# A change to a kernel

A Trainium2 kernel in Tile. Each change is traced through the code before it is run; then its result is given, and at the end why.

## The inputs

From the reference program:

~~~python
D_MODEL = 1024
BATCH = 1
SEQ = 128
DEPTH = 2
DEC_BATCH = 1
DEC_SEQ = 1024
PAST_LEN = 128
GRID_W = 64
N_EVEN = (DEPTH + 1) // 2
N_ODD = DEPTH // 2
HEAD_DIM = 64
ATTN_WIDTH = D_MODEL // 2
N_Q_HEADS = ATTN_WIDTH // HEAD_DIM
N_KV_HEADS = N_Q_HEADS // 4
Q_PER_KV = N_Q_HEADS // N_KV_HEADS
KV_WIDTH = N_KV_HEADS * HEAD_DIM
CONV_WIDTH = D_MODEL - ATTN_WIDTH
WINDOW = 128
BLOCK = 128
ROPE_BASE = 10000.0
ROPE_FREQS = HEAD_DIM // 4
ATTN_SCALE = HEAD_DIM ** -0.5
NEG = -1e30
POOL_WIDTH = D_MODEL
POOL_SIZES = (2, 4, 8, 16)
N_POOL_GROUPS = len(POOL_SIZES)
POOL_GROUP = POOL_WIDTH // N_POOL_GROUPS
EPS = 1e-6
EVEN_SIZES = (CONV_WIDTH, CONV_WIDTH, CONV_WIDTH, CONV_WIDTH, ATTN_WIDTH, KV_WIDTH, KV_WIDTH, ATTN_WIDTH)
EVEN_IN = sum(EVEN_SIZES)
EVEN_SPLITS = tuple(int(s) for s in np.cumsum(EVEN_SIZES)[:-1])
ODD_IN = 2 * POOL_WIDTH
kernel_name = "hybrid_diffusion_prefix_conv_swa_pool_step"
_first_inputs = setup_inputs
_narrow_inputs = setup_inputs
~~~

The reference program's inputs, by name, type and shape:

~~~text
x_prompt: float32 [1, 128, 1024]
x_sample: float32 [1, 1024, 1024]
cache_k: float32 [1, 1, 128, 2, 64]
cache_v: float32 [1, 1, 128, 2, 64]
c: float32 [1, 1024]
c_ctx: float32 [1024]
ada_w_e: float32 [1, 1024, 3072]
ada_b_e: float32 [1, 3072]
norm_g_e: float32 [1, 1024]
w_in_e: float32 [1, 1024, 3328]
conv_w: float32 [1, 3, 512]
conv_b: float32 [1, 512]
q_norm_g: float32 [1, 64]
k_norm_g: float32 [1, 64]
sink: float32 [1, 8]
w_out_e: float32 [1, 1024, 1024]
ada_w_o: float32 [1, 1024, 3072]
ada_b_o: float32 [1, 3072]
norm_g_o: float32 [1, 1024]
w_in_o: float32 [1, 1024, 2048]
pool_w: float32 [1, 4, 256, 256]
pool_scale: float32 [1, 1024]
w_out_o: float32 [1, 1024, 1024]
~~~

## The kernel

This version passes the check below. Parts that the changes do not touch are left out, as marked.

~~~python
from contextlib import ExitStack
import numpy as np
import concourse.bass as bass
import concourse.tile as tile
from concourse import mybir
from concourse._compat import with_exitstack
F32 = mybir.dt.float32
F32R = mybir.dt.float32r
AF = mybir.ActivationFunctionType
ALU = mybir.AluOpType
AX = mybir.AxisListType
PSUM = bass.MemoryType.PSUM
DRAM = bass.MemoryType.DRAM
P = 128
D = 1024
KT = D // P
NT = 9
CH = 384
NCH = 3
TOK = NT * P
NB = 8
EPS = 1e-6
NEG = -1e30
R_BE, R_GE, R_BO, R_GO, R_CW, R_CB, R_PS, R_END = 0, 24, 32, 56, 64, 76, 80, 88
U0, U1, UW = 8, 152, 1184
def f32(ap):
    return ap.bitcast(F32)
class Clock:
    def __init__(self):
        self.t, self.q, self.every = 0, {}, []
    def later(self, k, fn):
        self.q.setdefault(self.t + k, []).append(fn)
    def at(self, t, fn):
        self.q.setdefault(t, []).append(fn)
    def tick(self):
        self.t += 1
        for fn in self.q.pop(self.t, ()):
            fn()
        for fn in self.every:
            fn(self.t)
    def drain(self):
        while self.q:
            self.tick()
@with_exitstack
def trunk(ctx, tc, i, o):
    nc = tc.nc
    ctx.enter_context(tc.manual_schedule())
    S = ctx.enter_context(tc.tile_pool(name="S", bufs=1))
    ps = ctx.enter_context(tc.tile_pool(name="ps", bufs=1, space=PSUM))
    dram = ctx.enter_context(tc.tile_pool(name="dram", bufs=1, space=DRAM))
    V, A, T, G, Q = nc.vector, nc.scalar, nc.tensor, nc.gpsimd, nc.sync
    ck = Clock()
    later, tick = ck.later, ck.tick
    def acc(n=512):
        return ps.tile([P, n], F32, tag="acc", bufs=2, name="acc")
    def ptr(shape, dt=F32):
        return ps.tile(shape, dt, tag="tr", bufs=3, name="tr")
    def psc(n=512):
        return ps.tile([P, n], F32, tag="sc", bufs=2, name="sc")
    def po():
        return ps.tile([P, 512], F32, tag="o", bufs=1, name="po")
    def tt():
        return S.tile([P, 1024], F32, tag="t", bufs=2, name="t")
    def raw():
        return S.tile([P, 1024], F32, tag="raw", bufs=2, name="raw")
    def half_tile():
        return S.tile([P, 512], F32, tag="sg", bufs=2, name="sg")
    def wide():
        return S.tile([P, TOK], F32, tag="wide", bufs=1, name="wide")
    def split(hi, lo, src, eng=V):
        A.copy(hi, src)
        eng.tensor_tensor(out=lo, in0=src, in1=f32(hi), op=ALU.subtract)
    ident = S.tile([P, P], F32, name="ident")
    identr = S.tile([P, P], F32R, name="identr")
    ones2 = S.tile([P, 2], F32, name="ones2")
    onesr = S.tile([P, 2], F32R, name="onesr")
    mask = S.tile([P, 768], F32, name="mask")
    Lp = tc.tile_pool(name="L0", bufs=1, side="left")
    L = Lp.__enter__()
    rows = L.tile([P, P], F32, name="rows")
    crow = L.tile([16, P], F32, name="crow")
    colT = S.tile([P, R_END], F32, name="colT")
    bp1 = L.tile([P, 8], F32, name="bp1")
    gains = S.tile([P, 2, 64], F32, name="gains")
    sinkb = S.tile([P, 8], F32, name="sinkb")
    nsink = S.tile([P, 8], F32, name="nsink")
    epsc = S.tile([P, 1], F32, name="epsc")
    sc2 = S.tile([P, 2, KT], F32, name="sc2")
    c4 = L.tile([P, KT, 4], F32R, name="c4")
    ss = S.tile([P, 16], F32, name="ss")
    rstd = S.tile([P, 16], F32, name="rstd")
    sh_e = L.tile([P, KT, 2], F32, name="sh_e")
    s1_e = L.tile([P, KT, 2], F32, name="s1_e")
    sh_o = S.tile([P, KT, 2], F32, name="sh_o")
    s1_o = S.tile([P, KT, 2], F32, name="s1_o")
# ... lines 96 to 98 left out
    def load_rows(dst, r0, src):
        Q.dma_start(out=dst[r0:r0 + src.shape[0], :], in_=src)
    def vec(name):
        return i[name].rearrange("a (k p) -> (a k) p", p=P)
    load_rows(crow, 0, i["c_ctx"].rearrange("(k p) -> k p", p=P))
    load_rows(crow, 8, vec("c"))
    Q.dma_start(out=ident, in_=i["k_ident"])
    xs_dram, xp_dram = i["x_sample"][0], i["x_prompt"][0]
    def x_rows(src_p, src_s, t):
        return src_p if t == 0 else src_s[(t - 1) * P:t * P, :]
    def rsqrt(r, sq, scale, n, eng=G):
        m = S.tile([P, 10], F32, tag="nm_", bufs=2, name="nm_")[:, :n]
        eng.tensor_scalar(out=m, in0=sq, scalar1=scale, scalar2=EPS, op0=ALU.mult, op1=ALU.add)
        A.activation(r, sq, AF.Sqrt, scale=scale, bias=epsc)
        V.reciprocal(out=r, in_=r)
        eng.tensor_tensor(out=m, in0=m, in1=r, op=ALU.mult)
        eng.tensor_tensor(out=m, in0=m, in1=r, op=ALU.mult)
        eng.tensor_scalar(out=m, in0=m, scalar1=-0.5, scalar2=1.5, op0=ALU.mult, op1=ALU.add)
        eng.tensor_tensor(out=r, in0=r, in1=m, op=ALU.mult)
    def preload(fn):
        A.activation(ss[:, 15:16], epsc, fn)
    class Stream:
        def __init__(self, srcs, eng=G):
            self.eng = eng
            self.srcs, self.n_f, self.n_s, self.raws, self.w = srcs, 0, 0, {}, {}
            self.limit = len(srcs)
        def fetch(self, upto):
            while self.n_f < min(upto, self.limit):
                r = raw()
                src = self.srcs[self.n_f]
                v = r.rearrange("p (a b) -> p a b", a=src.shape[1])
                Q.dma_start(out=v, in_=src)
                self.raws[self.n_f] = v
                self.n_f += 1
        def split(self, upto, pieces=1, home=None, eng=None):
            while self.n_s < min(upto, self.limit):
                self.fetch(self.n_s + 1)
                r = self.raws.pop(self.n_s)
                pool, th, tl, bufs = home or (S, "hi", "lo", 2)
                wh = pool.tile(list(r.shape), F32R, tag=th, bufs=bufs, name="wh")
                wl = pool.tile(list(r.shape), F32R, tag=tl, bufs=bufs, name="wl")
                n = KT // pieces
                for k in range(0, KT, n):
                    split(wh[:, k:k + n], wl[:, k:k + n], r[:, k:k + n], eng or self.eng)
                self.w[self.n_s] = (wh, wl)
                self.n_s += 1
                self.fetch(self.n_s + 2)
        def start(self, k):
            self.split(k + 1)
            return self.w.pop(k)
    def wsrc(w, c0, n=P):
        return w[:, c0:c0 + n].rearrange("(k p) c -> p k c", p=P)
    def mm3(p, kt, lh, ll, rh, rl, first, last):
        T.matmul(p, lh, rh, start=first, stop=False)
        T.matmul(p, lh, rl, start=False, stop=False)
        T.matmul(p, ll, rh, start=False, stop=last)
    def zchunk(w, c, hh, hl, done):
        wh, wl = w
        p = acc(CH)
        sl = slice(c * CH, (c + 1) * CH)
        for kt in range(KT):
            mm3(p, kt, wh[:, kt, :], wl[:, kt, :], hh[:, kt, sl], hl[:, kt, sl], kt == 0, kt == KT - 1)
            if kt == KT - 1:
                later(2, lambda: done(c, p))
            if kt % 2 == 1:
                tick()
    def ztile(st, job, hh, hl, done, chunks=range(NCH)):
        w = st.start(job)
        later(3, lambda: st.split(job + 2))
        for c in chunks:
            zchunk(w, c, hh, hl, done)
    win = i["w_in_e"][0]
    C_BG, C_CG, C_XS, C_GA, C_Q, C_GB = 0, 512, 1024, 1536, 2048, 2816
    even_jobs = [("cg", 0), ("xs", 0), ("bg", 0)] + [("ga", j) for j in range(4)]
    even_jobs += [(part, j) for j in range(1, 4) for part in ("bg", "cg", "xs")] + [("gb", j) for j in range(4)]
    c0_of = {"bg": C_BG, "cg": C_CG, "xs": C_XS, "ga": C_GA, "gb": C_GB}
    st_e = Stream([wsrc(win, c0_of[part] + j * P) for part, j in even_jobs])
    X0 = S.tile([P, 4, 1024], F32, tag="y", bufs=2, name="X0")
    X1 = S.tile([P, 4, 1024], F32, tag="y", bufs=2, name="X1")
    X8 = tt()
    xt = [X0[:, k] for k in range(4)] + [X1[:, k] for k in range(4)] + [X8]
    hh = S.tile([P, KT, TOK], F32R, tag="hh", bufs=1, name="hh")
    hl = S.tile([P, KT, TOK], F32R, tag="hl", bufs=1, name="hl")
    wae = i["ada_w_e"][0]
    araw = {}
    def ada_load(kt):
        araw[kt] = L.tile([P, 2 * D], F32, tag="ar", bufs=3, name="ar")
        Q.dma_start(out=araw[kt], in_=wae[kt * P:(kt + 1) * P, 0:2 * D])
    def x_load(c):
        for t in range(3 * c, 3 * c + 3):
            Q.dma_start(out=xt[t], in_=x_rows(xp_dram, xs_dram, t))
    small = [(R_BE, vec("ada_b_e")), (R_GE, vec("norm_g_e")), (R_BO, vec("ada_b_o")), (R_GO, vec("norm_g_o")),
             (R_CW, i["conv_w"].rearrange("a w (k p) -> (a w k) p", p=P)), (R_CB, vec("conv_b")), (R_PS, vec("pool_scale"))]
    def small_load():
        if small:
            load_rows(rows, *small.pop(0))
# ... lines 195 to 207 left out
    def small_cols():
        pr = po()
        T.transpose(pr[:, :R_END], rows[:R_END, :], ident[:R_END, :R_END])
        V.tensor_copy(colT, pr[:, :R_END])
        V.tensor_scalar(out=bp1, in0=colT[:, R_BE + 8:R_BE + 16], scalar1=1.0, scalar2=None, op0=ALU.add)
    junk = tt()
    def square(t):
        A.activation(junk, xt[t], AF.Square, accum_out=ss[:, t:t + 1])
    def inv_rms(c, eng=G):
        t0 = 3 * c
        rsqrt(rstd[:, t0:t0 + 3], ss[:, t0:t0 + 3], 1.0 / D, 3, eng)
    def normed(t, act=False):
        if act:
            A.activation(xt[t], xt[t], AF.Copy, scale=rstd[:, t:t + 1])
        else:
            V.tensor_scalar(out=xt[t], in0=xt[t], scalar1=rstd[:, t:t + 1], scalar2=0.0, op0=ALU.mult, op1=ALU.add)
    ah, al = {}, {}
    def ada_split(kt):
        r = araw.pop(kt)
        for k in range(2):
            h_, l_ = (L.tile([P, D], F32R, tag=tag, bufs=3, name=tag) for tag in ("ah", "al"))
            n = D if kt < KT - 1 else 512
            for a in range(0, D, n):
                split(h_[:, a:a + n], l_[:, a:a + n], r[:, k * D + a:k * D + a + n], V)
            ah[kt, k], al[kt, k] = h_, l_
    pa = [acc(), acc(), psc(), psc()]
    def ada_mm(kt):
        for k in range(2):
            parts = [ah.pop((kt, k)), al.pop((kt, k))]
            jobs = [(c, n) for n in range(2) for c in range(2)] if kt < KT - 1 else [(c, n) for c in range(2) for n in range(2)]
            for c, n in jobs:
                T.matmul(pa[2 * k + c][:4, :], c4[:, kt, :], parts[n][:, c * 512:(c + 1) * 512],
                         start=(kt == 0 and n == 0), stop=(kt == KT - 1 and n == 1))
    def ada_cols():
        r = L.tile([4, 2 * D], F32, tag="ar", bufs=3, name="row")
# ... lines 243 to 251 left out
        m = L.tile([P, 2 * KT, 2], F32, name="m")
# ... lines 253 to 258 left out
    def x_T(c, kt):
        p = ptr([P, 3, P])
        for k in range(3):
            T.transpose(p[:, k, :], xt[3 * c + k][:, kt * P:(kt + 1) * P], ident)
        xps[c, kt] = p.rearrange("p a b -> p (a b)")
    xT0 = L.tile([P, KT, CH], F32, name="xT0")
    def keep(kt):
        p = xps.pop((0, kt))
        if kt % 2:
            V.tensor_copy(xT0[:, kt, :], p)
        else:
            A.copy(xT0[:, kt, :], p)
    hts = {}
    def modulate(c, kt):
        p = xT0[:, kt, :] if c == 0 else xps.pop((c, kt))
        ht = hts[c, kt] = L.tile([P, CH], F32, tag="ht", bufs=3, name="ht")
        for lo, hi, cond in (((0, P, 0), (P, CH, 1)) if c == 0 else ((0, CH, 1),)):
            s_, b_ = s1_e[:, kt, cond:cond + 1], sh_e[:, kt, cond:cond + 1]
            if c == 0 or kt % 2:
                V.tensor_scalar(out=ht[:, lo:hi], in0=p[:, lo:hi], scalar1=s_, scalar2=b_, op0=ALU.mult, op1=ALU.add)
            else:
                A.activation(ht[:, lo:hi], p[:, lo:hi], AF.Identity, scale=s_, bias=b_)
    def h_split(c, kt):
        cs = slice(c * CH, (c + 1) * CH)
        split(hh[:, kt, cs], hl[:, kt, cs], hts.pop((c, kt)), G if c else V)
# ... lines 284 to 313 left out
    def first_done(c):
        for n, fn in enumerate((conv_cg, conv_xs)):
            fn(0, c, a0[c][n])
    def first_tiles():
# ... lines 318 to 327 left out
        for n, (c, kt) in enumerate(order_0):
            if kt == 0:
                get = psc if c == 1 else acc
                a0[c] = [get(CH), get(CH)]
            sl = slice(c * CH, (c + 1) * CH)
            for z, (wh, wl) in zip(a0[c], w01):
                mm3(z, kt, wh[:, kt, :], wl[:, kt, :], hh[:, kt, sl], hl[:, kt, sl], kt == 0, kt == KT - 1)
            if kt == KT - 1:
                later(2, lambda c=c: first_done(c))
            if n + 3 < len(order_0) and order_0[n + 3][0] > 0:
                x_T(*order_0[n + 3])
            if n + 1 < len(order_0):
                h_split(*order_0[n + 1])
            if n + 2 < len(order_0):
                modulate(*order_0[n + 2])
            for f in extra.get(n, ()):
                f()
            tick()
    cv = {}
    def cs_(c):
        return slice(c * CH, (c + 1) * CH)
    def conv_cg(j, c, z):
        if c == 0:
            cv["p"] = wide()
        A.copy(cv["p"][:, cs_(c)], z)
# ... lines 353 to 358 left out
        def taps():
            for s0, s1 in ((0, P), (P, TOK)):
                for k, w in ((-1, w0_), (1, w2_)):
                    a, b = max(lo, s0, s0 - k), min(hi, s1, s1 - k)
                    if a < b:
                        V.scalar_tensor_tensor(out=d[:, a - lo:b - lo], in0=p[:, a + k:b + k], scalar=w, in1=d[:, a - lo:b - lo], op0=ALU.mult, op1=ALU.add)
            if j > 0:
                V.tensor_tensor(out=y[:, lo:hi], in0=y[:, lo:hi], in1=d, op=ALU.mult)
        later(1, taps)
    def conv_xs(j, c, z):
        p = cv["p"]
        V.tensor_tensor(out=p[:, cs_(c)], in0=z, in1=p[:, cs_(c)], op=ALU.mult)
        if c == NCH - 1:
            for k in range(NCH):
                later(1 + (3 if j < 3 else 1) * k, lambda k=k: conv_piece(j, k))
    def conv_bg(j, c, z):
        V.tensor_tensor(out=yc[:, j, cs_(c)], in0=z, in1=yc[:, j, cs_(c)], op=ALU.mult)
    def conv_ga(j, c, z):
        if j > 0:
            A.activation(yc[:, j, cs_(c)], z, AF.Silu)
            return
        sg = half_tile()[:, :CH]
        A.activation(sg, z, AF.Silu)
        V.tensor_tensor(out=yc[:, j, cs_(c)], in0=yc[:, j, cs_(c)], in1=sg, op=ALU.mult)
    first_tiles()
    Lp.__exit__(None, None, None)
    Q.dma_start(out=mask, in_=i["k_mask"])
    Q.dma_start(out=gains[:, 0, :], in_=i["q_norm_g"].to_broadcast([P, 64]))
    Q.dma_start(out=gains[:, 1, :], in_=i["k_norm_g"].to_broadcast([P, 64]))
    Q.dma_start(out=sinkb, in_=i["sink"].to_broadcast([P, 8]))
    V.tensor_scalar(out=nsink, in0=sinkb, scalar1=-1.0, scalar2=None, op0=ALU.mult)
    class AdaSums:
        def __init__(self, groups, get, bufs, get_s, rows, get_b, apart):
            self.get, self.bufs, self.get_s, self.rows, self.loads, self.steps, self.aw = get, bufs, get_s, rows, [], [], {}
            self.get_b, self.b = get_b, {}
            for n, (src, third, half, bias, dst) in enumerate(groups):
# ... lines 395 to 408 left out
        def fetch(self, upto):
            while self.n_l < min(upto, len(self.loads)):
                n, kt, src = self.loads[self.n_l]
                w = self.get().rearrange("p (r c) -> p r c", c=512)
                Q.dma_start(out=w, in_=src)
                for r in range(self.rows):
                    self.aw[n, kt + r] = w[:, r]
                self.n_l += 1
        def accum(self, n, kt):
            self.fetch((n * KT + kt) // self.rows + 1)
            w = self.aw.pop((n, kt))
            if kt == 0:
                self.p = [psc(), psc()]
            for cond in range(2):
                c = sc2[:, cond, kt:kt + 1]
                if kt == 0:
                    V.tensor_scalar(out=self.p[cond], in0=w, scalar1=c, scalar2=None, op0=ALU.mult)
                else:
                    V.scalar_tensor_tensor(out=self.p[cond], in0=w, scalar=c, in1=self.p[cond], op0=ALU.mult, op1=ALU.add)
            self.fetch((n * KT + kt + 1) // self.rows + self.bufs)
        def bias(self, n, src):
            self.s = {}
            if src is not None:
                self.b[n] = self.get_b()
                Q.dma_start(out=self.b[n][:1, :], in_=src)
        def prep(self, n, cond):
            self.s[n, cond] = self.get_s()
            split(self.s[n, cond][:, 0, :], self.s[n, cond][:, 1, :], self.p[cond])
        def fin(self, n, cond, half, dst):
            p = ptr([P, 512])
            s = self.s.pop((n, cond))
            for k in range(2):
                T.matmul(p[:2, :], onesr, s[:, k, :], start=(k == 0), stop=(k == 1))
            r = half_tile()
            if n not in self.b:
                A.copy(r[:1, :], p[:1, :])
            else:
                V.tensor_tensor(out=r[:1, :], in0=p[:1, :], in1=self.b[n][:1, :], op=ALU.add)
            Q.dma_start(out=dst[cond:cond + 1, half * 512:(half + 1) * 512], in_=r[:1, :])
        def hold(self):
            self.bufs = 0
        def move(self, get, bufs):
            self.get = get
            self.hold()
            while self.aw:
                self.pump()
            self.bufs = bufs
        def pump(self):
            if self.steps:
                self.steps.pop(0)()
    sums = {k: dram.tile([2, D], F32, name="sum_" + k) for k in ("gate_e", "sh", "sc", "gate_o")}
    Lp = tc.tile_pool(name="L1", bufs=1, side="left")
    L = Lp.__enter__()
    Ap = tc.tile_pool(name="A1", bufs=1, side="right")
    ada_pool = Ap.__enter__()
    Rp = tc.tile_pool(name="R1", bufs=1, side="right")
    R = Rp.__enter__()
    def aw_in(pool, tag, bufs):
        return lambda: pool.tile([P, 512], F32, tag=tag, bufs=bufs, name="aw")
    L1 = tc.tile_pool(name="L1w", bufs=1, side="left")
    ada = AdaSums([(wae, 2, h, i["ada_b_e"], sums["gate_e"]) for h in range(2)]
                  + [(i["ada_w_o"][0], th, h, None, sums[k]) for th, k in ((0, "sh"), (1, "sc")) for h in range(2)],
                  None, 5, lambda: ada_pool.tile([P, 2, 512], F32R, tag="as", bufs=2, name="as"), 1, None, True)
    wq_h = R.tile([P, KT, 512], F32R, name="wq_h")
    wq_l = R.tile([P, KT, 512], F32R, name="wq_l")
    wkv_h = L.tile([P, KT, 256], F32R, name="wkv_h")
    wkv_l = L.tile([P, KT, 256], F32R, name="wkv_l")
    Lw = L1.__enter__()
    ada.get, ada.get_b = aw_in(Lw, "aw", 5), lambda: Lw.tile([P, 512], F32, tag="b", bufs=1, name="b")
    yc = S.tile([P, 4, TOK], F32, tag="y", bufs=2, name="yc")
    qo = S.tile([P, NT, 4, P], F32, tag="y", bufs=2, name="qo")
    def load_cols(src, dst_h, dst_l, k0, nk, wait, eng=G):
        r = tt()
        v = r.rearrange("p (a b) -> p a b", a=nk)
        Q.dma_start(out=v, in_=src[k0 * P:(k0 + nk) * P, :].rearrange("(k p) c -> p k c", p=P))
        later(wait, lambda: split(dst_h[:, k0:k0 + nk, :], dst_l[:, k0:k0 + nk, :], v, eng))
    def out_gate(ft, c, z, batched):
        y = qo[:, 3 * c:3 * c + 3, ft, :]
        def fin(y, sg):
            A.activation(sg, sg if batched else z, AF.Silu)
            V.tensor_tensor(out=y, in0=y, in1=sg.rearrange("p (a b) -> p a b", b=P), op=ALU.mult)
        if not batched:
            fin(y, half_tile()[:, :CH])
            return
# ... lines 493 to 496 left out
        if c == NCH - 1:
            later(1, lambda: fin(qo[:, :, ft, :], p))
    conv_parts = {"cg": conv_cg, "xs": conv_xs, "bg": conv_bg, "ga": conv_ga}
    def even_tile(n, batched=False):
        part, j = even_jobs[n]
        if part == "gb":
            ztile(st_e, n, hh, hl, lambda c, z: out_gate(j, c, z, batched))
        else:
            ztile(st_e, n, hh, hl, lambda c, z: conv_parts[part](j, c, z))
    pace = [3, (0, 1)]
    def pump_ada(t):
        if t % pace[0] in pace[1]:
            ada.pump()
    ck.every.append(pump_ada)
    qkv_loads = [(win[:, C_Q:C_Q + 512], wq_h, wq_l, 2 * k, 2) for k in range(4)]
    qkv_loads += [(win[:, C_Q + 512:C_Q + 768], wkv_h, wkv_l, 4 * k, 4) for k in range(2)]
# ... lines 513 to 522 left out
    L1 = tc.tile_pool(name="L1k", bufs=1, side="left")
    Lk = L1.__enter__()
    kn = Lk.tile([P, NT, P], F32, name="kn")
    vn = Lk.tile([P, NT, P], F32, name="vn")
    box = {}
    def load_rope():
        box["rope"] = S.tile([P, 2, NB, 64], F32, tag="wide", bufs=1, name="rope")
        Q.dma_start(out=box["rope"], in_=i["k_rope"])
    later(4, load_rope)
    def heads(ap):
        return ap.rearrange("p (h d) -> p h d", d=64)
    def qkv_tile(t):
        pq, pk = acc(), ptr([P, 256])
        sl = slice(t * P, (t + 1) * P)
        s10 = S.tile([P, 10], F32, tag="s10", bufs=2, name="s10")
        r10 = S.tile([P, 10], F32, tag="r10", bufs=2, name="r10")
        qn = Lk.tile([P, 640], F32, tag="qn", bufs=1, name="qn")
        q3 = heads(qn)
        qdst = qo[:, t].rearrange("p a b -> p (a b)")
        def e0():
            box["sq"] = tt()
            A.activation(box["sq"][:, 0:512], pq, AF.Square)
            V.tensor_tensor(out=q3[:, 0:8], in0=heads(pq), in1=gains[:, 0:1, :].to_broadcast([P, 8, 64]), op=ALU.mult)
        def e1():
            sq = box["sq"]
            A.activation(sq[:, 512:640], pk[:, 0:128], AF.Square)
            V.tensor_tensor(out=q3[:, 8:10], in0=heads(pk[:, 0:128]), in1=gains[:, 1:2, :].to_broadcast([P, 2, 64]), op=ALU.mult)
            A.copy(vn[:, t, :], pk[:, 128:256])
            V.reduce_sum(s10, heads(sq[:, :640]), axis=AX.X)
            rsqrt(r10, s10, 1.0 / 64, 10)
# ... lines 553 to 596 left out
    kds = []
    def kd_tile(get, srcs):
        kd = get().rearrange("p (b g e d) -> p b g e d", g=2, e=2, d=64)
        for b, src in srcs:
            for g in range(2):
                for e in range(2):
                    Q.dma_start(out=kd[:, b:b + src.shape[1], g, e, :], in_=src[:, :, g * 64:(g + 1) * 64])
        kds.append(kd)
    KD_AT = {0: lambda: kd_tile(half_tile, ((0, kn[:, 0:1, :]), (1, i["cache_k"][0].rearrange("b t h d -> t b (h d)")))),
             4: lambda: kd_tile(raw, ((0, kn[:, 1:5, :]),)), 7: lambda: kd_tile(raw, ((0, kn[:, 5:8, :]),))}
    def first_beside():
        st_e.limit = 8
        st_e.split(8)
    for t in range(NT):
        if t == 7:
            assert not ada.steps, len(ada.steps)
            ck.every.remove(pump_ada)
            while ada.steps:
                ada.pump()
            later(1, first_beside)
        qkv_tile(t)
    cols_o = S.tile([P, 2, 2, KT], F32, name="cols_o")
    def odd_cols():
        for n, key in enumerate(("sh", "sc")):
            for cond in range(2):
                Q.dma_start(out=cols_o[:, n, cond, :], in_=sums[key][cond].rearrange("(k p) -> p k", p=P))
    def odd_mod():
        sv, cvw = (cols_o[:, n].rearrange("p a k -> p k a") for n in range(2))
        bc = lambda r: colT[:, r:r + 8].unsqueeze(2).to_broadcast([P, KT, 2])
        V.tensor_tensor(out=sh_o, in0=sv, in1=bc(R_BO), op=ALU.add)
        V.tensor_tensor(out=s1_o, in0=cvw, in1=bc(R_BO + 8), op=ALU.add)
        V.scalar_tensor_tensor(out=s1_o, in0=s1_o, scalar=1.0, in1=bc(R_GO), op0=ALU.add, op1=ALU.mult)
# ... lines 629 to 632 left out
    Rp = tc.tile_pool(name="R2", bufs=1, side="right")
    R = Rp.__enter__()
    kT = [R.tile([P, 2, 12 * P], F32R, name=f"kT{s}") for s in range(2)]
    vt = R.tile([P, 2, 10, 2, 64], F32R, name="vt")
    kvc = half_tile()
    vc = kvc[:, 0:128]
    Q.dma_start(out=vc, in_=i["cache_v"][0, 0].rearrange("t h d -> t (h d)"))
    C_POS, P_POS = (2, 5, 8), 11
    def col_of(b):
        return b + b // 2
    def cols(s, c0):
        return kT[s][:, :, c0 * P:(c0 + 1) * P]
    def v_split(v0, nb, src):
        dst = vt[:, :, v0:v0 + nb]
        split(dst[:, :, :, 0, :], dst[:, :, :, 1, :], src.rearrange("p b (g d) -> p g b d", g=2))
# ... lines 648 to 652 left out
        def place():
            split(cols(0, P_POS), cols(1, P_POS), p[:, 0])
            split(cols(0, C_POS[0]), cols(1, C_POS[0]), p[:, 1])
            for c in C_POS[1:]:
                A.copy(cols(0, c), f32(cols(0, C_POS[0])))
                V.tensor_copy(cols(1, c), f32(cols(1, C_POS[0])))
            v_split(9, 1, vn[:, 0:1, :])
            v_split(8, 1, vc.unsqueeze(1))
        later(1, place)
    def kv_half(half, g):
        p = ptr([P, 4, P])
        for b in range(4):
            T.transpose(p[:, b, :], kds[1 + half][:, b, g].rearrange("p a b -> p (a b)"), ident)
        def place():
            dst = [k[:, g, 6 * half * P:6 * (half + 1) * P].rearrange("p (a b) -> p a b", a=2)[:, :, 0:2 * P] for k in kT]
            split(*dst, p.rearrange("p (a c) b -> p a (c b)", a=2))
            if g == 1:
                v_split(4 * half, 4, vn[:, 1 + 4 * half:5 + 4 * half, :])
        later(1, place)
# ... lines 672 to 674 left out
    at = {}
    def segs(t):
        if t == 0:
            return P_POS, 1, [9], 256
        n = t - 1
        if n == 0:
            return 0, 3, [0, 1, 8], 384
        if n == NB - 1:
            return 8, 3, [8, n - 1, n], 0
        c0 = col_of(n - 1)
        order = [8 if c in C_POS else c - c // 3 for c in range(c0, c0 + 4)]
        return c0, 4, order, 128
    def nkeys(u):
        return segs(u[0])[1]
    def blocks(u):
        return segs(u[0])[2]
    ab = {}
    def att_bufs():
        ab["qT"] = S.tile([P, 2, 512], F32R, tag="t", bufs=2, name="qTb")
        ab["qd"] = S.tile([P, 2, 4, 2, 64], F32R, tag="t", bufs=2, name="qdb")
    def att_qd(u):
        t, g = u
        qd = ab["qd"][:, units.index(u) % 2]
        src = heads(qo[:, t, 2 * g:2 * g + 2, :].rearrange("p a b -> p (a b)"))
        split(qd[:, :, 0, :], qd[:, :, 1, :], src, G)
    def att_qT(u):
        p = ptr([P, 4, P], F32R)
        for h in range(4):
            T.transpose(p[:, h, :], ab["qd"][:, units.index(u) % 2, h].rearrange("p a b -> p (a b)"), identr)
        at[u, "pq"] = p
    def att_qc(u):
        qT = ab["qT"][:, units.index(u) % 2, :]
        A.copy(qT, f32(at.pop((u, "pq")).rearrange("p a b -> p (a b)")))
        at[u, "qT"] = qT
        for k in ("mx", "nm", "es", "dn"):
            at[u, k] = S.tile([P, 4], F32, tag=k, bufs=4, name=k)
    def att_sc(u, hs):
        t, g = u
        c0, n = segs(t)[:2]
        for h in hs:
            p = psc()
            for s in range(2):
                T.matmul(p[:, :n * P], at[u, "qT"][:, h * P:(h + 1) * P], kT[s][:, g, c0 * P:(c0 + n) * P], start=(s == 0), stop=(s == 1))
            at[u, "ps", h] = p
    def att_max(u, hs):
        t, g = u
        nk = nkeys(u) * P
        m0 = segs(t)[3]
        for h in hs:
            s = L.tile([P, 512], F32, tag="s", bufs=10, name="s")
            at[u, "s", h] = s
            V.tensor_tensor_reduce(out=s[:, :nk], in0=at.pop((u, "ps", h))[:, :nk], in1=mask[:, m0:m0 + nk],
                                   op0=ALU.add, op1=ALU.max, scale=1.0, scalar=-3e38, accum_out=at[u, "mx"][:, h:h + 1])
        hsl, gs = slice(hs[0], hs[-1] + 1), slice(4 * g + hs[0], 4 * g + hs[-1] + 1)
        V.scalar_tensor_tensor(out=at[u, "nm"][:, hsl], in0=at[u, "mx"][:, hsl], scalar=-0.125, in1=nsink[:, gs], op0=ALU.mult, op1=ALU.min)
    def att_exp(u, hs):
        nk = nkeys(u) * P
        for h in hs:
            s = at[u, "s", h][:, :nk]
            A.activation(s, s, AF.Exp, scale=0.125, bias=at[u, "nm"][:, h:h + 1], accum_out=at[u, "dn"][:, h:h + 1])
    def att_es(u):
        g = u[1]
        V.tensor_tensor(out=at[u, "es"], in0=at[u, "nm"], in1=sinkb[:, 4 * g:4 * g + 4], op=ALU.add)
    def att_ee(u):
        A.activation(at[u, "es"], at[u, "es"], AF.Exp)
    def att_den(u):
        V.tensor_tensor(out=at[u, "dn"], in0=at[u, "dn"], in1=at[u, "es"], op=ALU.add)
        V.reciprocal(out=at[u, "dn"], in_=at[u, "dn"])
    def att_p(u):
        nk = nkeys(u) * P
        for h in range(4):
            s = at[u, "s", h][:, :nk]
            G.tensor_scalar(out=s, in0=s, scalar1=at[u, "dn"][:, h:h + 1], scalar2=0.0, op0=ALU.mult, op1=ALU.add)
    def att_pT(u, kk):
        p = ptr([P, 4, P])
        for h in range(4):
            T.transpose(p[:, h, :], at[u, "s", h][:, kk * P:(kk + 1) * P], ident)
        at[u, "pp", kk] = p
    def att_pc(u, kk):
        pT = L.tile([P, 2, 512], F32R, tag="pT", bufs=3, name="pT")
        split(pT[:, 0, :], pT[:, 1, :], at.pop((u, "pp", kk)).rearrange("p a b -> p (a b)"))
        at[u, "pT", kk] = pT
    def att_av(u, kk):
        n = nkeys(u)
        if kk == 0:
            at[u, "o"] = po()
        v = vt[:, u[1], blocks(u)[kk]].rearrange("p a b -> p (a b)")
        pT = at.pop((u, "pT", kk))
        for s in range(2):
            T.matmul(at[u, "o"], v, pT[:, s, :], start=(kk == 0 and s == 0), stop=(kk == n - 1 and s == 1))
    def att_out(u):
        t, g = u
        tmp = L.tile([P, 2, P], F32, tag="om", bufs=1, name="om")
        p4 = at.pop((u, "o")).rearrange("p (f e q) -> p f e q", f=2, e=2)
        dst = qo[:, t, 2 * g:2 * g + 2, :]
        A.copy(tmp[0:64], p4[64:128, :, 0, :])
        A.copy(tmp[64:128], p4[0:64, :, 1, :])
        V.tensor_tensor(out=dst[0:64], in0=p4[0:64, :, 0, :], in1=tmp[0:64], op=ALU.add)
        V.tensor_tensor(out=dst[64:128], in0=p4[64:128, :, 1, :], in1=tmp[64:128], op=ALU.add)
    def plan_unit(u, t0):
        at_ = lambda k, f, *a: ck.at(t0 + k, lambda: f(u, *a))
        at_(0, att_qd)
        at_(3, att_qT)
# ... lines 778 to 794 left out
    def swap_L():
        nonlocal Lp, L
        L1.__exit__(None, None, None)
        Lp.__exit__(None, None, None)
        Lp = tc.tile_pool(name="L2", bufs=1, side="left")
        L = Lp.__enter__()
        att_bufs()
    t0 = ck.t + 10
    ck.at(t0, swap_L)
    def no_limit():
        st_e.limit = len(even_jobs)
        st_e.fetch(9)
# ... lines 807 to 814 left out
    def swap_pools(name):
        nonlocal Lp, Rp, L, R
        Lp.__exit__(None, None, None)
        Rp.__exit__(None, None, None)
        Lp = tc.tile_pool(name="L" + name, bufs=1, side="left")
        L = Lp.__enter__()
        Rp = tc.tile_pool(name="R" + name, bufs=1, side="right")
        R = Rp.__enter__()
    wo = {}
    def plan_wo(src, t0, gap, wait, name):
        def open_():
            swap_pools(name)
            for half, pool in enumerate((L, R)):
                wo[half] = (pool.tile([P, KT, 512], F32R, name=f"woh{half}"), pool.tile([P, KT, 512], F32R, name=f"wol{half}"))
        ck.at(t0, open_)
        for n in range(8):
            half, k = divmod(n, 4)
            ck.at(t0 + gap * n, lambda half=half, k=k: load_cols(src[:, half * 512:(half + 1) * 512], *wo[half], 2 * k, 2, wait, V))
    def ysplit(parts):
        yh = S.tile([P, KT, P], F32R, tag="hi", bufs=2, name="yh")
        yl = S.tile([P, KT, P], F32R, tag="lo", bufs=2, name="yl")
        for k, src in enumerate(parts):
            split(yh[:, 4 * k:4 * k + 4, :], yl[:, 4 * k:4 * k + 4, :], src)
        return yh, yl
    def load_gate(cond, key, dst):
        Q.dma_start(out=dst, in_=sums[key][cond:cond + 1, :].to_broadcast([P, D]))
    def out_phase(src_x, parts, gates, after, tail, n_t=NT, get_x=raw):
        def load_x(t):
            x = get_x()
            Q.dma_start(out=x, in_=src_x(t))
            return x
        nxt = [load_x(0), ysplit(parts(0))]
        for t in range(n_t):
            x, (yh, yl) = nxt
            gate = gates[0 if t == 0 else 1]
            def prefetch(t=t):
                nxt[:] = [load_x(t + 1), ysplit(parts(t + 1))]
            later(4, prefetch if t + 1 < n_t else tail)
            for c0, n in ((0, 512), (512, 512)):
                p = acc(n)
                hs = slice(c0, c0 + n)
                def evac(p=p, hs=hs, x=x, gate=gate, t=t):
                    tm = half_tile()[:, :hs.stop - hs.start]
                    V.tensor_tensor(out=tm, in0=p, in1=gate[:, hs], op=ALU.mult)
                    V.tensor_tensor(out=x[:, hs], in0=x[:, hs], in1=tm, op=ALU.add)
                    after(t, hs, x)
                half, ws = c0 // 512, slice(c0 % 512, c0 % 512 + n)
                for kt in range(KT):
# ... lines 863 to 865 left out
                    if kt % 2 == 1:
                        tick()
    plan_wo(i["w_out_e"][0], max(ck.q) + 1, 4, 5, "3")
    for n in range(17, 20):
        even_tile(n)
    gate_p, gate_s = tt(), S.tile([P, D], F32, tag="wide", bufs=1, name="gate_s")
    load_gate(0, "gate_e", gate_p)
    load_gate(1, "gate_e", gate_s)
    y1d = dram.tile([TOK, D], F32, name="y1d")
    hh2 = S.tile([P, KT, TOK], F32R, tag="hh", bufs=1, name="hh2")
    hl2 = S.tile([P, KT, TOK], F32R, tag="hl", bufs=1, name="hl2")
    def even_after(t, hs, x):
# ... lines 878 to 881 left out
        st = {}
        def norm():
            Q.dma_start(out=y1d[sl, :], in_=x)
            xn = tt()
            A.activation(xn, x, AF.Square, accum_out=ss[:, t:t + 1])
            rsqrt(rstd[:, t:t + 1], ss[:, t:t + 1], 1.0 / D, 1, V)
            V.tensor_scalar(out=xn, in0=x, scalar1=rstd[:, t:t + 1], scalar2=None, op0=ALU.mult)
            st["xn"] = xn
        def trans(q):
            p = ptr([P, 4, P])
            for k in range(4):
                T.transpose(p[:, k, :], st["xn"][:, (4 * q + k) * P:(4 * q + k + 1) * P], ident)
            st[q] = p
        def mod(q):
            if q == 0:
                st["h"] = tt()
            for k in range(4):
                kt = 4 * q + k
                A.activation(st["h"][:, kt * P:(kt + 1) * P], st[q][:, k, :], AF.Identity,
                             scale=s1_o[:, kt, cond:cond + 1], bias=sh_o[:, kt, cond:cond + 1])
        def fin():
            hv = st["h"].rearrange("p (k t) -> p k t", t=P)
            V.tensor_copy(hh2[:, :, sl], hv)
            V.tensor_tensor(out=hl2[:, :, sl], in0=hv, in1=f32(hh2[:, :, sl]), op=ALU.subtract)
# ... lines 906 to 916 left out
    def st_o_first():
        st_o.fetch(1)
        later(3, lambda: st_o.split(1, 2))
    out_phase(lambda t: x_rows(xp_dram, xs_dram, t), lambda t: (yc[:, :, t * P:(t + 1) * P], qo[:, t]), (gate_p, gate_s), even_after, st_o_first)
    swap_pools("4")
    ptab = L.tile([P, 4, 2, 2, 8], F32, name="ptab")
    Q.dma_start(out=ptab, in_=i["k_ptab"])
    ada = AdaSums([(i["ada_w_o"][0], 2, h, i["ada_b_o"], sums["gate_o"]) for h in range(2)], tt, 1,
                  lambda: S.tile([P, 2, 512], F32R, tag="wide", bufs=1, name="as"), 2, half_tile, False)
    zT = [S.tile([P, 4, TOK], F32, tag="y", bufs=2, name=f"zT{k}") for k in range(2)]
    ub = [L.tile([P, UW], F32, name=f"u{k}") for k in range(3)]
# ... lines 928 to 931 left out
    def pool_w_load(gi):
        r = tt()[:, :512].rearrange("p (a b) -> p a b", a=2)
        Q.dma_start(out=r, in_=i["pool_w"][0, gi].rearrange("(k p) c -> p k c", p=P))
        def fin():
            wh = L.tile([P, 2, 256], F32R, tag="pmh", bufs=2, name="pmh")
            wl = L.tile([P, 2, 256], F32R, tag="pml", bufs=2, name="pml")
            split(wh, wl, r)
            pws[gi] = (wh, wl)
        later(6, fin)
    def pool_chain(k):
# ... lines 942 to 946 left out
        def add(step):
            n = UW - (2 << step) + 1
            if step == 0:
                pw["s"] = L.tile([P, UW], F32, tag="pw", bufs=2, name="pw")
                V.tensor_tensor(out=pw["s"][:, 0:n], in0=u[:, 0:n], in1=u[:, 1:n + 1], op=ALU.add)
            else:
                s, d = pw["s"], 1 << step
                V.tensor_tensor(out=s[:, 0:n], in0=s[:, 0:n], in1=s[:, d:n + d], op=ALU.add)
        def mean():
            s = pw["s"]
            for si, (x0, n) in enumerate(((U0 - hw, P), (U1 - hw, D))):
                for e, c0 in ((0, x0), (1, x0 + n - hw)):
                    V.tensor_tensor(out=s[:, c0:c0 + hw], in0=s[:, c0:c0 + hw], in1=ptab[:, gi, si, e, :hw], op=ALU.mult)
            V.scalar_tensor_tensor(out=s[:, a:b], in0=s[:, a:b], scalar=1.0 / w, in1=u[:, U0:U1 + D], op0=ALU.mult, op1=ALU.subtract)
        def fin():
            s = pw["s"]
            dh = R.tile([P, TOK], F32R, tag="dh", bufs=3, name="dh")
            dl = R.tile([P, TOK], F32R, tag="dl", bufs=3, name="dl")
            for dst, src, n in ((0, U0 - hw, P), (P, U1 - hw, D)):
                split(dh[:, dst:dst + n], dl[:, dst:dst + n], s[:, src:src + n])
            dts[k] = (dh, dl)
# ... lines 968 to 972 left out
    def u_done(k, c, z):
        u = ub[k % 3]
        if c == 0:
            A.copy(u[:, U0:U0 + P], z[:, :P])
            A.copy(u[:, U1:U1 + 256], z[:, P:])
        else:
            b = U1 + 256 + (c - 1) * CH
            A.copy(u[:, b:b + CH], z)
        done_u[k] = done_u.get(k, 0) + 1
        if done_u[k] == NCH:
            pool_chain(k)
    def pool_mix(gi):
        wh, wl = pws.pop(gi)
        dd = [dts.pop(2 * gi + e) for e in range(2)]
        for ct in range(2):
            ft = 2 * gi + ct
            cs = slice(ct * P, (ct + 1) * P)
            for c in range(NCH):
                sl = slice(c * CH, (c + 1) * CH)
                p = acc(CH)
                for k2 in range(2):
                    dh, dl = dd[k2]
                    mm3(p, k2, wh[:, k2, cs], wl[:, k2, cs], dh[:, sl], dl[:, sl], k2 == 0, k2 == 1)
                later(2, lambda p=p, ft=ft, sl=sl: A.activation(zT[ft // 4][:, ft % 4, sl], p, AF.Copy, scale=colT[:, R_PS + ft:R_PS + ft + 1]))
                tick()
    def g_done(k, c, z):
        sg = half_tile()[:, :CH]
        A.activation(sg, z, AF.Silu)
        y = zT[k // 4][:, k % 4, c * CH:(c + 1) * CH]
        V.tensor_tensor(out=y, in0=y, in1=sg, op=ALU.mult)
    def pump_odd(t):
        if t % 2 == 0:
            ada.pump()
    td = dram.tile([4, 4, P, 512], F32, name="td")
    wow = i["w_out_o"][0]
    def plan_blocks(t0):
        def open_():
            swap_pools("5")
            for half, pool in enumerate((L, R)):
                wo[half] = (pool.tile([P, KT, 512], F32R, name=f"woh{half}"), pool.tile([P, KT, 512], F32R, name=f"wol{half}"))
        ck.at(t0, open_)
        def unit(j):
            r, sums_ = [], {}
            def load():
                for kt in (j, j + 4):
                    r.append(tt())
                    Q.dma_start(out=r[-1], in_=wow[kt * P:(kt + 1) * P, :])
            def weights(e, half):
                split(wo[half][0][:, j + 4 * e, :], wo[half][1][:, j + 4 * e, :], r[e][:, half * 512:(half + 1) * 512])
            def piece(ti):
                b11, b12, b21, b22 = (r[e][:, h * 512:(h + 1) * 512] for e in range(2) for h in range(2))
                if ti in (0, 2):
                    d = sums_[ti] = L.tile([P, 512], F32, tag="st", bufs=2, name="st")
                else:
                    d = {1: b11, 3: b21}[ti]
                a_, b_ = {0: (b12, b11), 1: (b22, sums_.get(0)), 2: (b22, b12), 3: (b21, b11)}[ti]
                V.tensor_tensor(out=d, in0=a_, in1=b_, op=ALU.subtract)
                Q.dma_start(out=td[ti, j], in_=d)
            load()
            for n, (e, half) in enumerate(((0, 0), (0, 1), (1, 0), (1, 1))):
                later(4 + n, lambda e=e, half=half: weights(e, half))
            for n, ti in enumerate((2, 0, 1, 3)):
                later(8 + 2 * n, lambda ti=ti: piece(ti))
        for j in range(4):
            ck.at(t0 + 1 + 18 * j, lambda j=j: unit(j))
    def odd_out():
        gate_p, gate_s = tt(), S.tile([P, D], F32, tag="wide", bufs=1, name="gate_s")
        load_gate(0, "gate_o", gate_p)
        load_gate(1, "gate_o", gate_s)
        dst = lambda t: x_rows(o["y_prompt"][0], o["y_sample"][0], t)
        blocks = {"11": [w[:, 0:4] for w in wo[0]], "21": [w[:, 4:8] for w in wo[0]], "22": [w[:, 4:8] for w in wo[1]]}
        xs = {}
        def open_blocks():
            ta, tb = (S.tile([P, 8192], F32R, tag=tag, bufs=1, name="tb") for tag in ("hh", "hl"))
            stage = []
            def load(ti, k):
                stage.append(raw())
                Q.dma_start(out=stage[-1].rearrange("p (k c) -> p k c", k=2), in_=td[ti, 2 * k:2 * k + 2].rearrange("k p c -> p k c"))
            def done(t_, k):
                split(t_[:, 0, 2 * k:2 * k + 2], t_[:, 1, 2 * k:2 * k + 2], stage.pop(0).rearrange("p (k c) -> p k c", k=2))
            pieces, at_tick = [], (3, 5, 7, 11, 13, 15, 17, 19)
            for ti in (1, 2, 0, 3):
                t_ = (ta, tb)[ti // 2][:, 4096 * (ti % 2):4096 * (ti % 2 + 1)].rearrange("p (h k c) -> p h k c", h=2, k=4)
                blocks["t%d" % (ti + 1)] = [t_[:, h] for h in range(2)]
                pieces += [(ti, k, t_) for k in range(2)]
            for n, (ti, k, t_) in enumerate(pieces):
                if n < 2:
                    load(ti, k)
                else:
                    later(at_tick[n - 2] + 1, lambda ti=ti, k=k: load(ti, k))
                later(at_tick[n], lambda t_=t_, k=k: done(t_, k))
            for e in range(2):
                later(at_tick[6 + e] + 1, lambda e=e: load_xs(0, e))
        def load_xs(pr, e):
            xs[pr, e] = raw()
            t = 1 + 2 * pr + e
            Q.dma_start(out=xs[pr, e], in_=y1d[t * P:(t + 1) * P, :])
        def y_(t, kh):
            return zT[kh][:, :, t * P:(t + 1) * P]
        n_a = [0]
        def slot():
            n_a[0] += 1
            return S.tile([P, 2, 4, P], F32R, tag=("hi", "lo")[n_a[0] % 2], bufs=2, name="ab")
        flat = lambda ap: ap.rearrange("p a b -> p (a b)")
        sf = {}
        def prep(pr, name):
            t1, t2 = 1 + 2 * pr, 2 + 2 * pr
            s = slot()
            part = mask[:, 0:512].rearrange("p (a b) -> p a b", b=P)
            sub = lambda out, a, b: V.tensor_tensor(out=out, in0=a, in1=b, op=ALU.subtract)
            if name == "p1":
                sf[pr] = [L.tile([P, 4, P], F32, tag="st", bufs=2, name="sf") for k in range(2)]
                G.tensor_tensor(out=sf[pr][0], in0=y_(t2, 0), in1=y_(t2, 1), op=ALU.add)
                G.tensor_tensor(out=sf[pr][1], in0=sf[pr][0], in1=y_(t1, 0), op=ALU.subtract)
                src = y_(t1, 0)
            elif name == "p2":
                src = y_(t1, 1)
            elif name == "p3":
                src = part
                sub(src, y_(t1, 1), sf[pr][1])
            elif name == "p4":
                src = y_(t2, 1)
            elif name == "p5":
                src = sf[pr][0]
            elif name == "p6":
                src = sf[pr][1]
            elif name == "p7":
                src = part
                sub(src, y_(t1, 0), y_(t2, 0))
            split(s[:, 0], s[:, 1], src)
            ready[pr, name] = s
        right = {"p1": "11", "p2": "21", "p3": "22", "p4": "t4", "p5": "t1", "p6": "t2", "p7": "t3"}
        orders = [["p1", "p2", "p3", "p6", "p7", "p5", "p4"]] + [["p1", "p2", "p6", "p7", "p5", "p3", "p4"]] * 3
        seq = [(pr, name) for pr in range(4) for name in orders[pr]]
        ready, tmp, seen = {}, {}, set()
        def out(pr, e, half, c, tm, store=True):
            hs = slice(half * 512, (half + 1) * 512)
            V.tensor_tensor(out=tm, in0=c, in1=gate_s[:, hs], op=ALU.mult)
            def add():
                if (pr, e) not in xs:
                    return later(1, add)
                x = xs[pr, e]
                V.tensor_tensor(out=x[:, hs], in0=x[:, hs], in1=tm, op=ALU.add)
                if store:
                    Q.dma_start(out=dst(1 + 2 * pr + e)[:, hs], in_=x[:, hs])
            add()
        def after(pr, name, p):
            add = lambda out, a, b: V.tensor_tensor(out=out, in0=a, in1=b, op=ALU.add)
            u2, u3 = (tmp[pr, "u"][:, k * 512:(k + 1) * 512] for k in range(2)) if (pr, "u") in tmp else (None, None)
            seen.add((pr, name))
            if name == "p1":
                tmp[pr, "p1"] = half_tile()
                A.copy(tmp[pr, "p1"], p)
            elif name == "p2":
                add(p, p, tmp[pr, "p1"])
                out(pr, 0, 0, p, half_tile())
            elif name == "p6":
                u = tmp[pr, "u"] = tt()
                add(u[:, 0:512], p, tmp[pr, "p1"])
            elif name == "p7":
                add(u3, p, u2)
                if pr == 3:
                    c = half_tile()
                    out(pr, 1, 0, u3, c, store=False)
            elif name == "p5":
                add(u2, p, u2)
                add(p, p, u3)
                out(pr, 1, 1, p, half_tile())
            elif name == "p4":
                if pr == 3:
                    out(pr, 1, 0, p, u3)
                else:
                    add(p, p, u3)
                    out(pr, 1, 0, p, u3)
                    later(1, lambda: load_xs(pr + 1, 1))
            if name == "p3":
                tmp[pr, "p3"] = p
            if name in ("p3", "p5") and {(pr, "p3"), (pr, "p5")} <= seen:
                p = tmp[pr, "p3"]
                add(p, p, u2)
                out(pr, 0, 1, p, u2)
                if pr < 3:
                    later(1, lambda: load_xs(pr + 1, 0))
        def first_pair():
            for n in range(2):
                prep(*seq[n])
        later(1, open_blocks)
        def nothing():
            pass
        out_phase(lambda t: y1d[t * P:(t + 1) * P, :], lambda t: (zT[0][:, :, t * P:(t + 1) * P], zT[1][:, :, t * P:(t + 1) * P]), (gate_p, gate_s),
                  lambda t, hs, x: Q.dma_start(out=dst(t)[:, hs], in_=x[:, hs]), first_pair, 1, tt)
        for n, (pr, name) in enumerate(seq):
            if n + 2 < len(seq):
                later(1, lambda n=n: prep(*seq[n + 2]))
            p = (acc, psc, lambda: ptr([P, 512]))[n % 3]()
            a = ready.pop((pr, name))
            bh, bl = blocks[right[name]]
            for kt in range(4):
                mm3(p, kt, a[:, 0, kt], a[:, 1, kt], bh[:, kt], bl[:, kt], kt == 0, kt == 3)
                if kt == 3:
                    later(1, lambda pr=pr, name=name, p=p: after(pr, name, p))
                if kt % 2 == 1:
                    tick()
    def u_chunk(n, w, c):
        zchunk(w, c, hh2, hl2, lambda c_, z: u_done(order[n], c_, z))
    later(1, lambda: pool_w_load(3))
    w_a = st_o.start(0)
    def more(n, upto):
        st_o.limit = n
        st_o.fetch(upto)
    more(2, 2)
    later(4, lambda: st_o.split(2))
    later(8, lambda: more(2 * KT, 3))
    u_chunk(0, w_a, 0)
    u_chunk(0, w_a, 1)
    w_b = st_o.start(1)
    u_chunk(1, w_b, 0)
    u_chunk(1, w_b, 1)
    u_chunk(0, w_a, 2)
    later(3, lambda: st_o.split(3))
    u_chunk(1, w_b, 2)
    preload(AF.Silu)
    for n in range(2, KT):
        w = st_o.start(n)
        later(3, lambda n=n: st_o.split(n + 2))
        if n % 2 == 0:
            pool_w_load(order[n] // 2)
        if n == 4:
            later(8, lambda: ck.every.append(pump_odd))
        for c in range(NCH):
            if n % 2 == 0 and n > 2 and c == 0:
                pool_mix(order[n] // 2 + 2)
            u_chunk(n, w, c)
    for n in range(KT):
        if n == 0:
            pool_mix(1)
        if n == 1:
            ck.every.remove(pump_odd)
            while ada.steps:
                ada.pump()
            pool_mix(0)
            plan_blocks(ck.t + 8)
        ztile(st_o, KT + n, hh2, hl2, lambda c, z, n=n: g_done(order[n], c, z))
    odd_out()
    ck.drain()
    Lp.__exit__(None, None, None)
    Rp.__exit__(None, None, None)
_INS = ["x_prompt", "x_sample", "cache_k", "cache_v", "c", "c_ctx", "ada_w_e", "ada_b_e", "norm_g_e", "w_in_e",
        "conv_w", "conv_b", "q_norm_g", "k_norm_g", "sink", "w_out_e", "ada_w_o", "ada_b_o", "norm_g_o", "w_in_o",
        "pool_w", "pool_scale", "w_out_o"]
_OUTS = [("y_prompt", (1, 128, 1024)), ("y_sample", (1, 1024, 1024)), ("new_cache_k", (1, 1, 128, 2, 64)), ("new_cache_v", (1, 1, 128, 2, 64))]
def _tables():
    f = np.float32
    q = np.arange(P)[:, None]
    j = np.arange(P)[None, :]
    mask = np.zeros((P, 768), f)
    mask[:, 128:256] = np.where(j >= q, 0, NEG)
    mask[:, 512:640] = np.where(j <= q, 0, NEG)
    inv = (f(10000.0) ** (-np.arange(16, dtype=f) / f(16))).astype(f)
    tok = np.arange(1024)
    row, col = (tok // 64).astype(f), (tok % 64).astype(f)
    ang = np.stack([row[:, None] * inv, col[:, None] * inv], axis=1).astype(f)
    cos, sin = np.cos(ang).astype(f), np.sin(ang).astype(f)
    rope = np.empty((2, 1024, 2, 2, 16), f)
    rope[0, :, :, 0], rope[0, :, :, 1] = cos, cos
    rope[1, :, :, 0], rope[1, :, :, 1] = -sin, sin
    rope = rope.reshape(2, 8, P, 64).transpose(2, 0, 1, 3)
    ptab = np.ones((P, 4, 2, 2, 8), f)
# ... lines 1241 to 1247 left out
def kernel(**inputs):
# ... lines 1249 to 1256 left out
    for name, a in arrays.items():
        ins[name[3:]] = nc.dram_tensor(name, a.shape, mybir.dt.from_np(a.dtype), kind="ExternalInput").ap()
    for name, shape in _OUTS:
        outs[name] = nc.dram_tensor("out_" + name, shape, F32, kind="ExternalOutput").ap()
# ... lines 1261 to 1265 left out
~~~

## The check

Each version is built for the chip and then run in the instruction-level simulator with its race detector on. The run must end, and the outputs must be finite and agree with the reference within bounds. A version can fail by a data race, a semaphore race, a deadlock, NaN or inf, wrong values, a read of memory that it has not written, or a refusal by the build. The simulator fills memory that was never written with NaN and refuses most reads of bytes that still belong to an earlier tile. Tile gives a tile its slot at its first write; tiles of one tag take their slots in the order in which the code first writes them, while other ready work may be reordered; a deadlock over slots is found when the kernel is built.

## Change 1, to the kernel above

~~~diff
--- before.py
+++ after.py
@@ -1064,9 +1064,9 @@
             for e in range(2):
                 later(at_tick[6 + e] + 1, lambda e=e: load_xs(0, e))
         def load_xs(pr, e):
-            xs[pr, e] = raw()
+            xs[pr, e] = (raw(), ck.t)
             t = 1 + 2 * pr + e
-            Q.dma_start(out=xs[pr, e], in_=y1d[t * P:(t + 1) * P, :])
+            Q.dma_start(out=xs[pr, e][0], in_=y1d[t * P:(t + 1) * P, :])
         def y_(t, kh):
             return zT[kh][:, :, t * P:(t + 1) * P]
         n_a = [0]
@@ -1104,16 +1104,19 @@
         right = {"p1": "11", "p2": "21", "p3": "22", "p4": "t4", "p5": "t1", "p6": "t2", "p7": "t3"}
         orders = [["p1", "p2", "p3", "p6", "p7", "p5", "p4"]] + [["p1", "p2", "p6", "p7", "p5", "p3", "p4"]] * 3
         seq = [(pr, name) for pr in range(4) for name in orders[pr]]
-        ready, tmp, seen = {}, {}, set()
+        ready, tmp, seen, n_out = {}, {}, set(), {}
         def out(pr, e, half, c, tm, store=True):
             hs = slice(half * 512, (half + 1) * 512)
             V.tensor_tensor(out=tm, in0=c, in1=gate_s[:, hs], op=ALU.mult)
             def add():
-                if (pr, e) not in xs:
+                if (pr, e) not in xs or ck.t < xs[pr, e][1] + 3:
                     return later(1, add)
-                x = xs[pr, e]
+                x = xs[pr, e][0]
                 V.tensor_tensor(out=x[:, hs], in0=x[:, hs], in1=tm, op=ALU.add)
                 if store:
+                    n_out[pr, e] = n_out.get((pr, e), 0) + 1
+                    if n_out[pr, e] == 2 and pr < 3:
+                        later(1, lambda: load_xs(pr + 1, e))
                     Q.dma_start(out=dst(1 + 2 * pr + e)[:, hs], in_=x[:, hs])
             add()
         def after(pr, name, p):
@@ -1144,15 +1147,12 @@
                 else:
                     add(p, p, u3)
                     out(pr, 1, 0, p, u3)
-                    later(1, lambda: load_xs(pr + 1, 1))
             if name == "p3":
                 tmp[pr, "p3"] = p
             if name in ("p3", "p5") and {(pr, "p3"), (pr, "p5")} <= seen:
                 p = tmp[pr, "p3"]
                 add(p, p, u2)
                 out(pr, 0, 1, p, u2)
-                if pr < 3:
-                    later(1, lambda: load_xs(pr + 1, 0))
         def first_pair():
             for n in range(2):
                 prep(*seq[n])
~~~

### Trace

1. The hunks in order.
 - Hunk 1: `load_xs` stores `(raw(), ck.t)` in `xs`, and the DMA writes `xs[pr, e][0]`. Tag "raw", bufs=2, [P, 1024] F32. No shape changes.
 - Hunk 2a: a dict `n_out` is added. `add` also retries while `ck.t < xs[pr, e][1] + 3`, and takes `x` from element 0.
 - Hunk 2b: with `store`, `n_out` is incremented, and at count 2 with `pr < 3` the call `later(1, load_xs(pr + 1, e))` is made.
 - Hunk 3: the reloads in the p4 branch and in the p3/p5 block are removed.
 - Memory touched: the "raw" slots, the `tm` tiles (tag "sg" bufs=2, or halves of the tag "t" tile `u`), and the order of trace on VectorE and on the sync queue.

2. Names and types. `xs` in `odd_out` is used only in `load_xs` and `add`, and both now use the tuple. `ck`, `n_out`, `pr` and `e` are in scope, and `pr`, `e` are arguments of `out`, so the lambda holds fixed values. Operands are the same tiles on VectorE and on the sync DMA queue, so no new operand form appears.

3. The tick base. Let T=0 be the start of the loop over `seq`. `later(1, open_blocks)` precedes `out_phase` with `n_t=1`, whose two halves give 4 ticks each, so `open_blocks` runs at T=-7. Three lines of `out_phase` are left out, but the tick lines are printed. `load_xs(0, 0)` is set 18 ticks on, T=11, and `load_xs(0, 1)` 20 ticks on, T=13. In the loop, item n ticks twice and its `after` is set by `later(1)` at kt 3, so it runs at T=2n+2.

4. Pair 0: p1 T=2, p2 T=4, p3 T=6, p6 T=8, p7 T=10, p5 T=12, p4 T=14.
 - Tile (0,0): `out(0,0,0)` writes its `tm` at T=4, and `out(0,0,1)` writes `u2` at T=12. Both adds must reach T=14 (11+3). At T=14 both run, the count becomes 2, and `load_xs(1, 0)` is set for T=15.
 - Tile (0,1): `out(0,1,1)` writes its `tm` at T=12, and `out(0,1,0)` writes `u3` at T=14. Both adds run at T=16, the count is 2, and `load_xs(1, 1)` goes to T=17.

5. Is a "sg" tile needed again before a postponed add has read the old one? That would put a VectorE or ScalarE write ahead of the read that frees its slot. The sequence:
 - sg A: p1 copy at T=2, last read by p6 at T=8.
 - sg B: p2 `tm` at T=4, now read at T=14.
 - sg C: p5 `tm` at T=12, takes A's slot, now read at T=16.
 - sg D: p1 of pair 1, n=7, at T=16, takes B's slot, freed by the T=14 add.
 - sg E: p2 of pair 1, n=8, at T=18, takes C's slot, freed at T=16.
 Each third tile is first written after the freeing add has been traced. D at T=16 needs only B, so the order inside tick 16 does not matter. No cycle forms here.

6. Is a `u` half overwritten while it serves as a delayed `tm`? `u2` becomes `tm` at T=12 and is read at T=14; in between p4 touches only `u3` and its own PSUM tile. `u3` becomes `tm` at T=14, after `add(p, p, u3)`, and is read at T=16. In p5 the line `add(p, p, u3)` comes before that. The next "t" tile is `u` of pair 1 at p6, n=9, T=20. Both halves of pair 0's `u` have had their last read by T=16, so neither the value nor the slot suffers.

7. PSUM. `out` reads `c` at once in the multiply by `gate_s`; only the SBUF add is delayed. The PSUM tile of p3 (n=2) is read at T=12 as before, so tags "acc", "sc" and "tr" keep their lifetimes.

8. The "raw" slots. The last stage tile is read by `done` at T=12 and the one before it at T=10; xs(0,0) enters at T=11 and xs(0,1) at T=13. xs(1,0) at T=15 needs xs(0,0)'s slot. Its two adds and two stores were traced at T=14, since the reload comes by `later(1)` although the lambda is registered above the store line. xs(1,1) at T=17 needs the slot of xs(0,1), whose stores are traced at T=16. On the sync queue the T=15 load waits for stores issued ahead of it, and those wait on VectorE adds traced earlier; the T=16 stores behind it wait on nothing after it. The Trainium skill's DMA page says that sharing a queue does not order completions and that the completion semaphore does; the tile release waits on all accessors, the two stores included, so the overwrite is ordered.

9. Pair 1 (a middle trip): p1 T=16, p2 T=18, p6 T=20, p7 T=22, p5 T=24, p3 T=26, p4 T=28. xs(1,0) was loaded at T=15, ready from T=18, so `out(1,0,0)` adds at T=18 with no delay. xs(1,1) is ready from T=20, and its first use is T=24. The second stores fall at T=26 for e=0 and T=28 for e=1, giving loads of pair 2 at T=27 and T=29, the ticks that the removed lines gave. Pair 2 likewise: p1 at T=30, stores complete at T=40 and T=42, loads of pair 3 at T=41 and T=43.

10. Pair 3 (the last): p1 T=44, p2 T=46, p7 T=50, p5 T=52, p3 T=54, p4 T=56. The loads from T=41 and T=43 are ready by 44 and 46. The p7 add has `store=False`, so it is not counted, and `pr < 3` bars a load of pair 4. p4 adds the remainder and stores half 0 once. Could a miscount start a reload early in pairs 0 to 2? Each tile there has exactly two stored `out` calls: p2 and the p3/p5 block for e=0, p5 and p4 for e=1. Count 2 is therefore the last use of the tile.

11. Does every load happen, and does every retry end? Loads for pairs 1 to 3 follow from two finished adds of the pair before, as traced. A retry ends three ticks after the load, and `ck.drain()` would run any left at the end; none are. `y1d` rows are read at the same indices as before, the first pair at unchanged ticks. Sums and scales are unchanged.

12. Weighing. The riskiest new access is the delayed read of the "sg" tile from pair 0's p2 at T=14, and the one from p5 at T=16, against the next "sg" writes at T=16 and T=18. `ck.t < xs[pr, e][1] + 3` ends the delay two ticks ahead of each. The reload is guarded by `n_out[pr, e] == 2` with `later(1, ...)`. No fault was found, so a pass is the forecast.

Verdict before the run: it passes the check (chance of passing: 95 in 100).

### Result

The version passed the check.

## Why change 1 passed

A near version deadlocked:

~~~text
DeadlockException: Deadlock detected!
Tile sf_8333 (needed by I-8335, InstTensorTensor from kernel.py::1085) is waiting for a slot of tag 'st' of pool 'L5' (bufs=2); all of that tag's slots are held by sf_8175, sf_8176.
Tile raw_8204 (needed by I-8205, InstDMACopy from kernel.py::1069) is waiting for a slot of tag 'raw' (without tag= or offset=, a tile's tag is its name) of pool 'S' (bufs=2); all of that tag's slots are held by raw_8172, raw_8202.
If the tiles on a line above must be live at the same time, raise bufs= for their tag or give some of them another tag.
  line 1261, in kernel: with tile.TileContext(nc) as tc:
~~~

From that version to this one:

~~~diff
--- before.py
+++ after.py
@@ -1105,14 +1105,17 @@
         orders = [["p1", "p2", "p3", "p6", "p7", "p5", "p4"]] + [["p1", "p2", "p6", "p7", "p5", "p3", "p4"]] * 3
         seq = [(pr, name) for pr in range(4) for name in orders[pr]]
-        ready, tmp, seen = {}, {}, set()
+        ready, tmp, seen, n_out = {}, {}, set(), {}
         def out(pr, e, half, c, tm, store=True):
             hs = slice(half * 512, (half + 1) * 512)
             V.tensor_tensor(out=tm, in0=c, in1=gate_s[:, hs], op=ALU.mult)
             def add():
-                if (pr, e) not in xs or ck.t < xs[pr, e][1] + 4:
+                if (pr, e) not in xs or ck.t < xs[pr, e][1] + 3:
                     return later(1, add)
                 x = xs[pr, e][0]
                 V.tensor_tensor(out=x[:, hs], in0=x[:, hs], in1=tm, op=ALU.add)
                 if store:
+                    n_out[pr, e] = n_out.get((pr, e), 0) + 1
+                    if n_out[pr, e] == 2 and pr < 3:
+                        later(1, lambda: load_xs(pr + 1, e))
                     Q.dma_start(out=dst(1 + 2 * pr + e)[:, hs], in_=x[:, hs])
             add()
@@ -1145,5 +1148,4 @@
                     add(p, p, u3)
                     out(pr, 1, 0, p, u3)
-                    later(1, lambda: load_xs(pr + 1, 1))
             if name == "p3":
                 tmp[pr, "p3"] = p
@@ -1152,6 +1154,4 @@
                 add(p, p, u2)
                 out(pr, 0, 1, p, u2)
-                if pr < 3:
-                    later(1, lambda: load_xs(pr + 1, 0))
         def first_pair():
             for n in range(2):
~~~

The weak place is the hand-over of a "raw" slot (bufs=2). `add` now waits until `ck.t` is three ticks past the load, so an old tile's stores are traced late. xs(0,0) is loaded at tick 11 of the loop over `seq`, and its second store falls at tick 14. A reload traced before that store stands ahead of it on the sync queue, yet needs the slot that the store must release.

`if n_out[pr, e] == 2 and pr < 3:` with `later(1, ...)` ties the reload to the second store. The loads of pair 1 move to ticks 15 and 17, after the stores of ticks 14 and 16.

The near version kept `later(1, lambda: load_xs(pr + 1, 0))`, which fires at tick 13, while the add waited until tick 15. The ids fit: raw_8172 is likely xs(0,0), raw_8202 xs(0,1) and raw_8204, next after its DMA, xs(1,0). I-8205 waits for a slot whose stores lie behind it. VectorE then likely stops at pair 1's first add, so sf_8175 and sf_8176 stay held and sf_8333 waits.

The rule comes from the message, with the queue order of the trace. The kernel before the change kept the reload lines safely, because its `add` ran at once when the tile was loaded.

On a chip. No chip run of this version is shown, and a pass in the simulator leaves that open.

The trace in hindsight. Step 8 decided it: it placed the tick 15 load behind both tick 14 stores, and step 10 showed that count 2 is the last stored use. The recount gives the same ticks: 14 and 16 for pair 0's adds, 15, 17, 27, 29, 41 and 43 for the reloads. The result settles the doubts over the "sg" and "t" lifetimes in steps 5 and 6 for this build. Step 3 rested partly on `out_phase`, of which three lines are left out; its tick lines are printed, and the near message's ids agree with the count.

To carry over. When a change delays the last use of a tile in a bufs-limited tag under a manual schedule, check that the next load into that slot is traced after the delayed stores on the same queue.
